# A change to a kernel

A Trainium2 kernel in Tile. Each change is traced through the code before it is run; then its result is given, and at the end why.

## The inputs

From the reference program:

~~~python
D_MODEL = 2048
BATCH = 1
SEQ = 256
DEPTH = 1
N_META = 16
BLOCK_Q = 128
D_MIX = D_MODEL
D_ATTN = D_MIX // 2
D_CONV = D_MIX - D_ATTN
ATTN_HEAD_DIM = 128
N_ATTN_HEADS = D_ATTN // ATTN_HEAD_DIM
CONV_GROUP_DIM = 128
N_CONV_GROUPS = D_CONV // CONV_GROUP_DIM
GROUP_DIM = 128
N_GROUPS = D_MIX // GROUP_DIM
CONV_WIDTH = 3
D_FF = -(-8 * D_MODEL // (3 * 256)) * 256
D_IN = 3 * D_ATTN + 3 * D_CONV + N_ATTN_HEADS
EPS = 1e-6
NEG = -1e30
HEAD_DIM = 128
ATTN_WIDTH = D_MODEL // 2
ATTN_HEADS = ATTN_WIDTH // HEAD_DIM
POOL_WIDTH = D_MODEL // 2
POOL_WINDOWS = (2, 4, 8, 16)
POOL_GROUPS = len(POOL_WINDOWS)
POOL_GROUP_WIDTH = POOL_WIDTH // POOL_GROUPS
DILATED_PATTERNS = ((128, 1), (512, 4), (2048, 16))
SUB_BLOCK = 128
D_FF_2 = 4 * D_MODEL
ROPE_THETA = 10000.0
LN_EPS = 1e-5
DEEPNORM_ALPHA = (2.0 * DEPTH) ** 0.25
DEEPNORM_BETA = (8.0 * DEPTH) ** -0.25
IN_WIDTH = 3 * ATTN_WIDTH + POOL_WIDTH + 2 * D_MODEL
_drawn_inputs = setup_inputs
def setup_inputs(seed=0):
    out = dict(first_inputs(seed))
    for name, value in second_inputs(seed + 1).items():
        if name != "x":
            out[name + "_2"] = value
    return out
def setup_inputs(seed=0):
    import zlib
    import numpy as np
    out = dict(_drawn_inputs(seed))
    spreads = {}
    factors = {'out_gain': 3.715,
     'norm_ffn': 5.068,
     'final_norm': 2.877,
     'pool_scale_2': 4.137,
     'ln_mix_b_2': 2.691,
     'ln_ff_b_2': 2.769}
    for name, (base, spread) in spreads.items():
        noise = np.random.default_rng([zlib.crc32(name.encode()), seed]).standard_normal(out[name].shape)
        drawn = base * np.exp(spread * noise) if base else spread * noise
        out[name] = __import__('jax').numpy.asarray(drawn.astype(out[name].dtype))
    for name, factor in factors.items():
        out[name] = (out[name] * factor).astype(out[name].dtype)
    return out
~~~

## The kernel

This version passes the check below. Parts that the changes do not touch are left out, as marked.

~~~python
import numpy as np
from contextlib import ExitStack
import concourse.bass as bass
import concourse.tile as tile
from concourse import mybir
from concourse._compat import with_exitstack
F32 = mybir.dt.float32
F32R = mybir.dt.float32r
I32 = mybir.dt.int32
AF = mybir.ActivationFunctionType
OP = mybir.AluOpType
AX = mybir.AxisListType
PSUM = bass.MemoryType.PSUM
P = 128
D = 2048
KD = D // P
SEQ = 256
META = 16
T1 = SEQ + META
H = 8
DFF = 5632
DFF2 = 8192
EPS = 1e-6
LN_EPS = 1e-5
NEG = -1e30
SCALE = 128.0 ** -0.5
ALPHA = 2.0 ** 0.25
WINDOWS = (2, 4, 8, 16)
TWO_PI = 2.0 * np.pi
C_NMIX, C_CONV, C_GAIN, C_NFFN, C_NFIN, C_PSC, C_LNG, C_LNB, C_BF, N_PAR = (
# ... lines 31 to 33 left out
def _split_2pi():
    parts, rest = [], TWO_PI
    for _ in range(2):
        e = np.floor(np.log2(rest))
        unit = 2.0 ** (e - 11)
# ... lines 39 to 44 left out
def block_kernel(ctx: ExitStack, tc: tile.TileContext, xT, params, cst, invc, msk, positions,
# ... lines 46 to 48 left out
    UK = 2
    wraw = ctx.enter_context(tc.tile_pool(name="wraw", bufs=4))
    whi = ctx.enter_context(tc.tile_pool(name="whi", bufs=4))
    wlo = ctx.enter_context(tc.tile_pool(name="wlo", bufs=4))
    cp = ctx.enter_context(tc.tile_pool(name="cp", bufs=1))
    act = ctx.enter_context(tc.tile_pool(name="act", bufs=14))
    sm = ctx.enter_context(tc.tile_pool(name="sm", bufs=15))
    ev = ctx.enter_context(tc.tile_pool(name="ev", bufs=6))
    tiny = ctx.enter_context(tc.tile_pool(name="tiny", bufs=8))
    psm = ctx.enter_context(tc.tile_pool(name="psm", bufs=5, space=PSUM))
    pss = ctx.enter_context(tc.tile_pool(name="pss", bufs=3, space=PSUM))
    uid = [0]
    def nm(s):
        uid[0] += 1
        return f"{s}_{uid[0]}"
    def big(shape, dt=F32, s="big"):
        return act.tile(shape, dt, tag="act", name=nm(s))
    def small(n=SEQ, s="sm", dt=F32, p=P):
        return sm.tile([p, n], dt, tag="sm", name=nm(s))
    def evac(n=SEQ, s="ev"):
        return ev.tile([P, n], F32, tag="ev", name=nm(s))
    def bank(s="pm"):
        return psm.tile([P, 512], F32, tag="pm", name=nm(s))
# ... lines 72 to 77 stand in the diff
            return S.preload_act_table_set(name)
# ... lines 79 to 113 stand in the diff
        t = evac(s="fb")
        S.copy(t, ps[:, SEQ:])
        V.tensor_add(t, ps[:, :SEQ], t)
        return t
    def split_to(dst, src, n=None):
        S.copy(dst[:, 0], src)
        V.tensor_sub(dst[:, 1], src, dst[:, 0].bitcast(F32))
    def split_scaled(dst, src, g):
        S.activation(dst[:, 0], src, AF.Copy, scale=g)
        V.scalar_tensor_tensor(dst[:, 1], src, g, dst[:, 0].bitcast(F32), op0=OP.mult, op1=OP.subtract)
    def newton_rsqrt(dst, v, n, p=P):
# ... lines 125 to 127 left out
        last = S.activation(r, r, AF.Exp, scale=-0.5)
# ... lines 129 to 131 left out
        V.scalar_tensor_tensor(dst, a, 1.5, r, op0=OP.add, op1=OP.mult)
        return last
    def rsqrt(dst, src, mul, eps, n, p=P):
        v = small(n, "rv", p=p)
        V.tensor_scalar(v, src, mul, eps, op0=OP.mult, op1=OP.add)
        return newton_rsqrt(dst, v, n, p)
    par = cp.tile([P, N_PAR], F32, name="par")
    cs = cp.tile([P, N_CST], F32, name="cs")
    mk = cp.tile([P, N_2], F32, name="mk")
# ... lines 141 to 199 stand in the diff
    V.tensor_copy(ang, pi)
    V.tensor_scalar_mul(ang, ang, cs[:, K_FRQ:K_FRQ + 1])
    MAGIC = 1.5 * 2.0 ** 23
    kk_ = small(s="kk")
    V.tensor_scalar(kk_, ang, float(np.float32(1.0 / TWO_PI)), MAGIC, op0=OP.mult, op1=OP.add)
    V.tensor_scalar_add(kk_, kk_, -MAGIC)
    kh = small(s="kh")
    V.tensor_scalar(kh, kk_, 1.0 / 2048, MAGIC, op0=OP.mult, op1=OP.add)
# ... lines 208 to 210 left out
        for part in (kh, kk_):
# ... lines 212 to 215 left out
    S.activation(cos, ang, AF.Abs)
    V.tensor_scalar(cos, cos, -1.0, float(np.float32(np.pi / 2)), op0=OP.mult, op1=OP.add)
    with tc.issue_after(loaded.ins):
        S.activation(sin, ang, AF.Sin)
        last = S.activation(cos, cos, AF.Sin)
    loaded = tables("natural_log_exp_and_others", last)
    V.tensor_scalar_mul(sin, sin, cs[:, K_SGN:K_SGN + 1])
    for g in range(2):
# ... lines 224 to 293 stand in the diff
        rsqrt(r, pg[:, :SEQ], 1.0 / P, EPS, SEQ)
        V.scalar_tensor_tensor(o, o, par[:, C_GAIN + gi:C_GAIN + gi + 1], r, op0=OP.mult, op1=OP.mult)
        split_to(ys[gi // 4][:, gi % 4], o)
    def heads1():
        for h in range(H):
            ps_ = []
            for i in range(2):
                n = META + (i + 1) * P
                s = side()
                mm(s[:, :n], q1[:, h, i * P:(i + 1) * P], k1[:, h, :n], start=True, stop=False)
                for a in range(2):
                    mm(s[:, :n], sel[:, h], cr[a][:, :n], start=False, stop=(a == 1))
                p = small(T1, "p")[:, :n]
                m0 = M_1 + i * 144
                V.scalar_tensor_tensor(p, s[:, :n], cq[:, i, h:h + 1], mk[:, m0:m0 + n],
                                       op0=OP.add, op1=OP.add)
                mx = tiny.tile([P, 1], F32, tag="t1", name=nm("mx"))
                V.tensor_reduce(mx, p, axis=AX.X, op=OP.max, negate=True)
                l = tiny.tile([P, 1], F32, tag="t1", name=nm("l"))
                S.activation(p, p, AF.Exp, bias=mx, accum_out=l)
                V.reciprocal(l, l)
# ... lines 315 to 321 stand in the diff
                for j in range(i + 1):
                    nc.tensor.transpose(pt[:, j * P:(j + 1) * P], p[:, META + j * P:META + (j + 1) * P], ident)
                nc.tensor.transpose(pt[:META, 2 * P:3 * P], p[:, :META], ident)
                t = small(SEQ, "pT")
# ... lines 326 to 336 stand in the diff
            S.activation(sq, po[:, :SEQ], AF.Square)
# ... lines 338 to 353 stand in the diff
        for f in range(4):
            w = [par[:, C_CONV + j * 8 + g * 4 + f:C_CONV + j * 8 + g * 4 + f + 1] for j in range(3)]
            S.activation(cv[:, f], u[:, f, 0:SEQ], AF.Copy, scale=w[0])
# ... lines 357 to 370 stand in the diff
        else:
            t = evac(s="sq")
            S.activation(t, v, AF.Square)
            V.tensor_add(acc, acc, t)
    def ones_sum(acc):
        p = side()
        mm(p[:, :SEQ], ones, acc, start=True, stop=True)
        return p[:, :SEQ]
    hres = [big([P, 8, SEQ], s="hres") for _ in range(2)]
    hs = []
    nc.gpsimd.dma_start(mk, msk[:, M_2:M_2 + N_2])
    for g in range(4):
        xr = big([P, 4, SEQ], s="xres")
# ... lines 384 to 390 stand in the diff
            hv = hres[j // 8][:, j % 8]
            V.tensor_add(hv, ps[:, :SEQ], t)
# ... lines 393 to 399 stand in the diff
        for g in range(g0, g1):
            gt = big([P, 4, SEQ], s="gt")
            for f, ps in enumerate(ws_group(w_gate, g * 512, hs, KD)):
                t = fold(ps)
                V.tensor_mul(t, t, rs2)
                silu = S.activation(gt[:, f], t, AF.Silu)
            hc = big([P, 4, 2, SEQ], F32R, s="hid")
            hid.append(hc)
            for f, ps in enumerate(ws_group(w_up, g * 512, hs, KD)):
                t = fold(ps)
                V.tensor_mul(t, t, rs2)
                V.tensor_mul(t, t, gt[:, f])
                split_to(hc[:, f], t)
        wd = w_down[g0 * 512:g1 * 512]
        for g in range(4):
            if part == 1:
# ... lines 416 to 422 stand in the diff
                V.tensor_add(t, ps[:, SEQ:], hv)
                V.tensor_add(hv, ps[:, :SEQ], t)
                if part == 1:
                    split_scaled(xc[:, f], hv, par[:, C_NFIN + j:C_NFIN + j + 1])
# ... lines 427 to 481 stand in the diff
        sw = small(s="sw")
        S.copy(sw[0:64], t[64:128])
        S.copy(sw[64:128], t[0:64])
        V.tensor_mul(dst, t, rope[:, a, 0])
        V.tensor_mul(sw, sw, rope[:, a, 1])
        V.tensor_add(dst, dst, sw)
    heads_last = [None]
    def heads2(g, q, k, v):
        for f in range(4):
            ps_ = []
            for i in range(2):
                n = (i + 1) * P
                m0 = i * P
                s = side()
                mm(s[:, :n], q[:, f, i * P:(i + 1) * P], k[:, f, :n], start=True, stop=True)
                s2 = small(s="s2")
                V.tensor_add(s2[:, :n], s[:, :n], mk[:, m0:m0 + n])
                mx = tiny.tile([P, 1], F32, tag="t1", name=nm("mx"))
                V.tensor_reduce(mx, s2[:, :n], axis=AX.X, op=OP.max, negate=True)
                p = small(s="p2")
                with tc.issue_after(loaded.ins):
                    heads_last[0] = S.activation(p[:, :n], s2[:, :n], AF.Exp, bias=mx)
                l = tiny.tile([P, 1], F32, tag="t1", name=nm("l"))
                V.scalar_tensor_tensor(p[:, :n], p[:, :n], 1.0, mk[:, M_CNT - M_2 + m0:M_CNT - M_2 + m0 + n],
                                       op0=OP.mult, op1=OP.mult, accum_out=l)
                V.reciprocal(l, l)
# ... lines 508 to 513 stand in the diff
            nc.tensor.transpose(pt[:, 2 * P:3 * P], ps_[1][:, P:2 * P], ident)
            t0 = small(s="pT0")
            S.copy(t0, pt[:, :2 * P])
            t1 = small(P, "pT1")
            V.tensor_copy(t1, pt[:, 2 * P:3 * P])
            yield
            po = side()
            mm(po[:, :SEQ], v[:, 0, f], t0, start=True, stop=False)
            mm(po[:, P:SEQ], v[:, 1, f], t1, start=False, stop=True)
            d = oa[g][:, f]
# ... lines 524 to 544 stand in the diff
            wh, wl = load_unit(w_in2, k0, UK, 2048 + g * 512)
            for kk in range(UK):
# ... lines 547 to 559 stand in the diff
            V.scalar_tensor_tensor(hv, hv, par[:, C_NFIN + j:C_NFIN + j + 1], rs3a,
# ... lines 561 to 577 stand in the diff
    loaded = tables("natural_log_exp_and_others", last)
    ms = []
    for g in range(4):
        mc = big([P, 4, 2, SEQ], F32R, s="ms")
        ms.append(mc)
        ma = big([P, 4, SEQ], s="ma")
        ga = gates[g // 2][:, g % 2]
        gp = gates[2 + g // 2][:, g % 2]
        for f, ps in enumerate(ws_group(w_ba, g * 512, oa, 8)):
            t = fold(ps)
            V.tensor_mul(ma[:, f], t, ga[:, f])
        for f, ps in enumerate(ws_group(w_bp, g * 512, yp, 8)):
# ... lines 590 to 592 left out
            split_to(mc[:, f], t)
    acc_m = acc
    acc_1, acc_2, m0, d = (rope[:, a // 2, a % 2] for a in range(4))
    def sums(j, hv):
        if j == 0:
            S.copy(acc_1, hv)
            S.activation(acc_2, hv, AF.Square)
            V.tensor_scalar_add(acc_2, acc_2, LN_EPS * D / P)
            return
        t = evac(s="sq")
        S.activation(t, hv, AF.Square)
        if j < KD - 1:
            V.tensor_add(acc_1, acc_1, hv)
            V.tensor_add(acc_2, acc_2, t)
        else:
            for p, v, a in ((p_1, hv, acc_1), (p_2, t, acc_2)):
                mm(p[:, :SEQ], ones, a, start=True, stop=False)
                mm(p[:, :SEQ], ones, v, start=False, stop=True)
    def shift():
        S.activation(m0, ones_sum(acc_m), AF.Copy, scale=1.0 / (8 * P))
        yield
        for j in list(range(8, KD)) + list(range(8)):
            hv = hres[j // 8][:, j % 8]
            V.tensor_sub(hv, hv, m0)
            if j < 8:
                sums(j, hv)
            if j % 4 == 3 or j in (1, 5):
                yield
    p_1 = p_2 = None
# ... lines 622 to 628 stand in the diff
            V.tensor_add(t, ps[:, SEQ:], hv)
            V.tensor_add(hv, ps[:, :SEQ], t)
            if j == 0:
                V.tensor_copy(acc_m, hv)
# ... lines 633 to 644 stand in the diff
    var = small(s="var")
    V.scalar_tensor_tensor(var, p_2[:, :SEQ], 1.0 / D, d2, op0=OP.mult, op1=OP.subtract)
    rs4 = rs1[:, :SEQ]
    newton_rsqrt(rs4, var, SEQ)
    x3s = [big([P, 4, 2, SEQ], F32R, s="x3s") for _ in range(4)]
    for j in range(KD):
# ... lines 651 to 663 stand in the diff
    def finish(i):
        mv = tiny.tile([P, 2], F32, tag="mv", name=nm("mv"))
        V.bn_aggr(mv, stats[i].rearrange("p a b -> p (a b)"))
        r = tiny.tile([P, 1], F32, tag="t1", name=nm("r"))
        rsqrt(r, mv[:, 1:2], 1.0, LN_EPS, 1)
        b = tiny.tile([P, 1], F32, tag="t1", name=nm("b"))
        V.scalar_tensor_tensor(b, mv[:, 0:1], -1.0, r, op0=OP.mult, op1=OP.mult)
        for g in (3, 0, 1, 2):
            y = res[i][:, g]
            s = slice(g * 512, (g + 1) * 512)
            if g == 3:
                S.activation(y, y, AF.Identity, scale=r, bias=b)
                G.tensor_mul(y, y, lng[:, s])
                G.tensor_add(y, y, lnb[:, s])
# ... lines 678 to 684 stand in the diff
            hc = big([P, 4, 2, SEQ], F32R, s="hid2")
            hid.append(hc)
            for f, ps in enumerate(ws_group(w_ff1, g * 512, x3s, KD)):
                t = fold(ps)
# ... lines 689 to 694 stand in the diff
                        j = g * 4 + f
                        nc.tensor.transpose(pt[:, f * P:(f + 1) * P],
                                            hres[j // 8][:, j % 8, i * P:(i + 1) * P], ident)
                    S.activation(res[i][:, g], pt, AF.Copy, scale=ALPHA)
        if part == 1:
            lng = big([P, D], s="lng")
            nc.gpsimd.dma_start(lng, bass.AP(tensor=ln_g.tensor, offset=ln_g.offset, ap=[[0, P], [1, D]]))
            lnb = big([P, D], s="lnb")
            nc.gpsimd.dma_start(lnb, bass.AP(tensor=ln_b.tensor, offset=ln_b.offset, ap=[[0, P], [1, D]]))
        for g in range(4):
            po = [bank() for _ in range(2)]
            end = []
            def products(i, k0, wh, wl):
# ... lines 708 to 716 stand in the diff
                    end.append((k0, wh, wl))
                    continue
                for i in range(2):
                    products(i, k0, wh, wl)
            for i in range(2):
                for unit in end:
                    products(i, *unit)
# ... lines 724 to 728 left out
def _constants():
# ... lines 730 to 749 left out
    invc = np.stack([(1.0 / np.minimum(t, w)).astype(np.float32) for w in WINDOWS])
    return c, m, invc
def kernel(**inputs):
# ... lines 753 to 757 left out
    params = np.zeros((P, N_PAR), np.float32)
# ... lines 759 to 768 left out
    cst, msk, invc = _constants()
# ... lines 770 to 782 left out
    args = [nc.dram_tensor(n, v.shape, mybir.dt.from_np(v.dtype), kind="ExternalInput").ap()
            for n, v in arrays.items()]
    args.append(nc.dram_tensor("out_0", (SEQ, D), F32, kind="ExternalOutput").ap())
# ... lines 786 to 789 left out
~~~

## The check

Each version is built for the chip and then run in the instruction-level simulator with its race detector on. The run must end, and the outputs must be finite and agree with the reference within bounds. A version can fail by a data race, a semaphore race, a deadlock, NaN or inf, wrong values, a read of memory that it has not written, or a refusal by the build. The simulator fills memory that was never written with NaN and refuses most reads of bytes that still belong to an earlier tile. Tile gives a tile its slot at its first write; tiles of one tag take their slots in the order in which the code first writes them, while other ready work may be reordered; a deadlock over slots is found when the kernel is built.

## Change 1, to the kernel above

~~~diff
--- before.py
+++ after.py
@@ -72,6 +72,7 @@
     def side(s="ps"):
         return pss.tile([P, 512], F32, tag="ps", name=nm(s))
     mm = nc.tensor.matmul
+    END = object()
     V, S, G = nc.vector, nc.scalar, nc.gpsimd
     def tables(name, after=None):
         if after is None:
@@ -79,35 +80,50 @@
         with tc.issue_after(after.ins):
             return S.preload_act_table_set(name)
     loaded = tables("natural_log_exp_and_others")
-    def load_unit(w, k0, nk, c0, n=512):
+    lanes = ([], [])
+    newest = [None]
+    def product(*a, **k):
+        newest[0] = mm(*a, **k)
+    def tick():
+        for lane in lanes:
+            while lane:
+                with tc.issue_after(newest[0].ins):
+                    if next(lane[0], END) is not END:
+                        break
+                    lane.pop(0)
+    def drain():
+        while any(lanes):
+            tick()
+    def load_unit(w, k0, nk, c0, n=512, apart=False):
         r = wraw.tile([P, nk, n], F32, tag="wr", name=nm("wr"))
-        nc.sync.dma_start(r, w[k0 * P:(k0 + nk) * P, c0:c0 + n].rearrange("(k p) f -> p k f", p=P))
         h = whi.tile([P, nk, n], F32R, tag="wh", name=nm("wh"))
-        S.copy(h, r)
         lo = wlo.tile([P, nk, n], F32R, tag="wl", name=nm("wl"))
-        V.tensor_sub(lo, r, h.bitcast(F32))
+        src = w[k0 * P:(k0 + nk) * P, c0:c0 + n].rearrange("(k p) f -> p k f", p=P)
+        for k in ([slice(i, i + 1) for i in range(nk)] if apart else [slice(0, nk)]):
+            nc.sync.dma_start(r[:, k], src[:, k])
+            S.copy(h[:, k], r[:, k])
+            V.tensor_sub(lo[:, k], r[:, k], h[:, k].bitcast(F32))
         return h, lo
-    def ws_group(w, c0, xs, K, nf=4, between=None, stagger=False):
-        ps = [bank() for _ in range(nf)]
+    def ws_group(w, c0, xs, K, stagger=0):
+        ps = [bank() for _ in range(4)]
         def products(f, k0, wh, wl):
             for kk in range(UK):
                 k = k0 + kk
                 x = xs[k // 4][:, k % 4]
                 s = slice(f * P, (f + 1) * P)
-                mm(ps[f], wh[:, kk, s], x.rearrange("p a t -> p (a t)"), start=(k == 0), stop=False)
-                mm(ps[f][:, :SEQ], wl[:, kk, s], x[:, 0], start=False, stop=(k == K - 1))
-        tail = []
+                product(ps[f], wh[:, kk, s], x.rearrange("p a t -> p (a t)"), start=(k == 0), stop=False)
+                product(ps[f][:, :SEQ], wl[:, kk, s], x[:, 0], start=False, stop=(k == K - 1))
+        end = []
         for k0 in range(0, K, UK):
-            wh, wl = load_unit(w, k0, UK, c0, nf * P)
-            if stagger and k0 >= K - 3 * UK:
-                tail.append((k0, wh, wl))
+            wh, wl = load_unit(w, k0, UK, c0)
+            if k0 >= K - stagger * UK:
+                end.append((k0, wh, wl))
                 continue
-            for f in range(nf):
+            for f in range(4):
                 products(f, k0, wh, wl)
-            if between is not None:
-                between()
-        for f in range(nf if tail else 0):
-            for unit in tail:
+            tick()
+        for f in range(4 if end else 0):
+            for unit in end:
                 products(f, *unit)
         return ps
     def fold(ps):
@@ -141,59 +157,70 @@
     ident = cs[:, K_ID:K_ID + P]
     ones = cs[:, K_ONE:K_ONE + P]
     xs1 = []
-    nc.sync.dma_start(par, params)
-    for c in range(4):
+    sums1 = []
+    made1 = []
+    def load_x(c):
         xr = big([P, 4, T1], s="xr")
-        if c == 0:
-            for k in range(0, 4, 2):
-                nc.sync.dma_start(xr[:, k:k + 2], xT[k * P:(k + 2) * P, :].rearrange("(k p) t -> p k t", p=P))
-        else:
-            S.dma_start(xr, xT[c * 512:(c + 1) * 512, :].rearrange("(k p) t -> p k t", p=P))
+        for k in range(0, 4, 2 if c == 0 else 4):
+            n = 2 if c == 0 else 4
+            src = xT[(4 * c + k) * P:(4 * c + k + n) * P, :].rearrange("(k p) t -> p k t", p=P)
+            nc.sync.dma_start(xr[:, k:k + n], src)
         xc = big([P, 4, 2, T1], F32R, s="xs")
         for k in range(4):
             split_scaled(xc[:, k], xr[:, k], par[:, C_NMIX + 4 * c + k:C_NMIX + 4 * c + k + 1])
         xs1.append(xc)
+        sq = big([P, 4, T1], s="sq")
+        made = G.tensor_mul(sq, xr, xr)
+        made1.append(made)
         if c == 0:
-            sq0 = big([P, 4, T1], s="sq")
-            made = G.tensor_mul(sq0, xr, xr)
+            sums1.append(sq)
             with tc.issue_after(made.ins):
                 nc.gpsimd.dma_start(cs, cst)
                 nc.gpsimd.dma_start(mk[:, :N_1], msk[:, M_1:M_1 + N_1])
         else:
-            sq = big([P, 4, T1], s="sq")
-            G.tensor_mul(sq, xr, xr)
-            (V if c == 3 else G).tensor_add(sq0, sq0, sq)
-    ssq = small(T1, "ssq")
-    V.tensor_reduce(ssq, sq0.rearrange("p k t -> p t k"), axis=AX.X, op=OP.add)
+            G.tensor_add(sums1[0], sums1[0], sq)
+    nc.sync.dma_start(par, params)
+    load_x(0)
     rs1 = cp.tile([P, T1], F32, name="rs1")
     acc = cp.tile([P, SEQ], F32, name="acc")
     rope = cp.tile([P, 2, 2, SEQ], F32, name="rope")
-    pq = side()
-    mm(pq[:, :T1], ones, ssq, start=True, stop=True)
-    last = rsqrt(rs1, pq[:, :T1], 1.0 / D, EPS, T1)
-    def ws1_group(c0, t0, between=None):
+    def norm1():
+        yield
+        for h in (2, 1):
+            G.tensor_add(sums1[0][:, :h], sums1[0][:, :h], sums1[0][:, h:2 * h])
+        yield
+        yield
+        pq = side()
+        mm(pq[:, :T1], ones, sums1[0][:, 0], start=True, stop=True)
+        last1.append(rsqrt(rs1, pq[:, :T1], 1.0 / D, EPS, T1))
+    last1 = []
+    def ws1_group(c0, t0, first=False):
         n = T1 - t0
         ps = [bank() for _ in range(4)]
         for k0 in range(0, KD, UK):
-            wh, wl = load_unit(w_in, k0, UK, c0)
+            wh, wl = load_unit(w_in, k0, UK, c0, apart=first and k0 == 0)
+            if first and k0 // UK in (0, 2, 3):
+                load_x(len(xs1))
             for f in range(4):
                 for kk in range(UK):
                     k = k0 + kk
                     s = slice(f * P, (f + 1) * P)
                     xh, xl = xs1[k // 4][:, k % 4, 0, t0:], xs1[k // 4][:, k % 4, 1, t0:]
-                    mm(ps[f][:, :n], wh[:, kk, s], xh, start=(k == 0), stop=False)
-                    mm(ps[f][:, :n], wh[:, kk, s], xl, start=False, stop=False)
-                    mm(ps[f][:, :n], wl[:, kk, s], xh, start=False, stop=(k == KD - 1))
-            if between is not None:
-                between()
+                    product(ps[f][:, :n], wh[:, kk, s], xh, start=(k == 0), stop=False)
+                    product(ps[f][:, :n], wh[:, kk, s], xl, start=False, stop=False)
+                    product(ps[f][:, :n], wl[:, kk, s], xh, start=False, stop=(k == KD - 1))
+            if first and k0 == 12:
+                lanes[0].append(norm1())
+            tick()
         return ps
     q1 = big([P, H, SEQ], s="q1")
     k1 = big([P, H, T1], s="k1")
     for g in range(2):
-        for f, ps in enumerate(ws1_group(g * 512, META)):
+        for f, ps in enumerate(ws1_group(g * 512, META, first=(g == 0))):
             V.scalar_tensor_tensor(q1[:, g * 4 + f], ps[:, :SEQ], SCALE, rs1[:, META:],
                                    op0=OP.mult, op1=OP.mult)
-    loaded = tables("trig_and_small", last)
+    drain()
+    loaded = tables("trig_and_small", last1[0])
     pi = small(SEQ, "pi", I32)
     nc.gpsimd.dma_start(pi, bass.AP(tensor=positions.tensor, offset=positions.offset, ap=[[0, P], [1, SEQ]]))
     ang = small(s="ang")
@@ -224,70 +251,78 @@
         for f, ps in enumerate(ws1_group(1024 + g * 512, 0)):
             V.tensor_mul(k1[:, g * 4 + f], ps[:, :T1], rs1)
     wfr = tiny.tile([P, KD, H], F32, tag="wfr", name="wfr", bufs=1)
-    nc.gpsimd.dma_start(wfr, w_in[:, 6144:6152].rearrange("(k p) f -> p k f", p=P))
+    with tc.issue_after(made1[0].ins):
+        nc.gpsimd.dma_start(wfr, w_in[:, 6144:6152].rearrange("(k p) f -> p k f", p=P))
     wf = big([P, KD, P], F32R, s="wf")
     G.memset(wf.bitcast(F32), 0.0)
-    S.copy(wf[:, :, 0:H], wfr)
-    V.tensor_sub(wf[:, :, 32:32 + H], wfr, wf[:, :, 0:H].bitcast(F32))
-    pf = side()
-    for k in range(KD):
-        for a in range(2):
-            mm(pf[:, :T1], wf[:, k], xs1[k // 4][:, k % 4, a], start=(k == 0 and a == 0),
-               stop=(k == KD - 1 and a == 1))
-    f0 = small(T1, "f0", p=H)
-    S.copy(f0, pf[32:32 + H, :T1])
-    f1 = small(T1, "f1", p=H)
-    V.tensor_add(f1, pf[0:H, :T1], f0)
-    V.tensor_mul(f1, f1, rs1[0:H])
-    V.tensor_scalar_add(f1, f1, par[0:H, C_BF:C_BF + 1])
-    fe = small(T1, "fe", p=H)
-    S.activation(fe, f1, AF.Abs)
-    S.activation(fe, fe, AF.Exp, scale=-1.0)
-    fz = small(T1, "fz", p=H)
-    V.tensor_scalar_add(fz, fe, 2.0)
-    V.reciprocal(fz, fz)
-    V.tensor_mul(fz, fz, fe)
-    fz2 = small(T1, "fz2", p=H)
-    V.tensor_mul(fz2, fz, fz)
-    fp = small(T1, "fp", p=H)
-    V.tensor_scalar_mul(fp, fz2, 1.0 / 17)
-    for n in (15, 13, 11, 9, 7, 5, 3):
-        V.scalar_tensor_tensor(fp, fp, 1.0 / n, fz2, op0=OP.add, op1=OP.mult)
-    V.scalar_tensor_tensor(fp, fp, 1.0, fz, op0=OP.add, op1=OP.mult)
-    V.tensor_scalar_mul(fp, fp, 2.0)
-    lf = small(T1, "lf", p=H)
-    V.scalar_tensor_tensor(lf, f1, 0.0, fp, op0=OP.min, op1=OP.subtract)
-    cc = small(T1, "cc", p=H)
-    one8 = small(T1, "one8", p=H)
-    V.memset(one8, 1.0)
-    V.tensor_tensor_scan(cc, one8, lf, 0.0, op0=OP.mult, op1=OP.add)
-    cr = [small(T1, "cr", F32R, p=H) for _ in range(2)]
-    S.activation(cr[0], cc, AF.Copy, scale=-1.0)
-    V.scalar_tensor_tensor(cr[1], cc, -1.0, cr[0].bitcast(F32), op0=OP.mult, op1=OP.subtract)
+    cr = []
     sel = big([H, H, P], F32R, s="sel")
     v1m = cp.tile([META, H, P], F32, name="v1m")
-    S.copy(sel, ident[0:H, 0:H].unsqueeze(2).to_broadcast([H, H, P]))
     cq = cp.tile([P, 2, H], F32, name="cq")
-    for i in range(2):
+    def forget():
+        S.copy(wf[:, :, 0:H], wfr)
+        V.tensor_sub(wf[:, :, 32:32 + H], wfr, wf[:, :, 0:H].bitcast(F32))
+        S.copy(sel, ident[0:H, 0:H].unsqueeze(2).to_broadcast([H, H, P]))
+        yield
+        pf = side()
+        for k in range(KD):
+            for a in range(2):
+                mm(pf[:, :T1], wf[:, k], xs1[k // 4][:, k % 4, a], start=(k == 0 and a == 0),
+                   stop=(k == KD - 1 and a == 1))
+        yield
+        f0 = small(T1, "f0", p=H)
+        S.copy(f0, pf[32:32 + H, :T1])
+        f1 = small(T1, "f1", p=H)
+        V.tensor_add(f1, pf[0:H, :T1], f0)
+        V.tensor_mul(f1, f1, rs1[0:H])
+        V.tensor_scalar_add(f1, f1, par[0:H, C_BF:C_BF + 1])
+        fe = small(T1, "fe", p=H)
+        S.activation(fe, f1, AF.Abs)
+        S.activation(fe, fe, AF.Exp, scale=-1.0)
+        fz = small(T1, "fz", p=H)
+        V.tensor_scalar_add(fz, fe, 2.0)
+        V.reciprocal(fz, fz)
+        V.tensor_mul(fz, fz, fe)
+        fz2 = small(T1, "fz2", p=H)
+        V.tensor_mul(fz2, fz, fz)
+        fp = small(T1, "fp", p=H)
+        V.tensor_scalar_mul(fp, fz2, 1.0 / 17)
+        for n in (15, 13, 11, 9, 7, 5, 3):
+            V.scalar_tensor_tensor(fp, fp, 1.0 / n, fz2, op0=OP.add, op1=OP.mult)
+        V.scalar_tensor_tensor(fp, fp, 1.0, fz, op0=OP.add, op1=OP.mult)
+        V.tensor_scalar_mul(fp, fp, 2.0)
+        lf = small(T1, "lf", p=H)
+        V.scalar_tensor_tensor(lf, f1, 0.0, fp, op0=OP.min, op1=OP.subtract)
+        cc = small(T1, "cc", p=H)
+        one8 = small(T1, "one8", p=H)
+        V.memset(one8, 1.0)
+        V.tensor_tensor_scan(cc, one8, lf, 0.0, op0=OP.mult, op1=OP.add)
+        cr.extend(small(T1, "cr", F32R, p=H) for _ in range(2))
+        S.activation(cr[0], cc, AF.Copy, scale=-1.0)
+        V.scalar_tensor_tensor(cr[1], cc, -1.0, cr[0].bitcast(F32), op0=OP.mult, op1=OP.subtract)
+        for _ in range(4):
+            yield
+        for i in range(2):
+            pt = side()
+            nc.tensor.transpose(pt[:, :H], cc[:, META + i * P:META + (i + 1) * P], ident[0:H, 0:H])
+            V.tensor_copy(cq[:, i], pt[:, :H])
+    lanes[0].append(forget())
+    v1 = big([P, 2, H, P], s="v1")
+    def turn_v(h, vT):
+        yield
         pt = side()
-        nc.tensor.transpose(pt[:, :H], cc[:, META + i * P:META + (i + 1) * P], ident[0:H, 0:H])
-        V.tensor_copy(cq[:, i], pt[:, :H])
-    v1 = big([P, 2, H, P], s="v1")
+        nc.tensor.transpose(pt[:, 0:P], vT[:, META:META + P], ident)
+        nc.tensor.transpose(pt[:, P:2 * P], vT[:, META + P:], ident)
+        nc.tensor.transpose(pt[:META, 2 * P:3 * P], vT[:, 0:META], ident)
+        S.copy(v1[:, :, h], pt[:, :2 * P].rearrange("p (a d) -> p a d", a=2))
+        V.tensor_copy(v1m[:, h], pt[:META, 2 * P:3 * P])
     for g in range(2):
         for f, ps in enumerate(ws1_group(2048 + g * 512, 0)):
-            h = g * 4 + f
             vT = evac(T1, "vT")
             V.tensor_mul(vT, ps[:, :T1], rs1)
-            pt = side()
-            nc.tensor.transpose(pt[:, 0:P], vT[:, META:META + P], ident)
-            nc.tensor.transpose(pt[:, P:2 * P], vT[:, META + P:], ident)
-            nc.tensor.transpose(pt[:META, 2 * P:3 * P], vT[:, 0:META], ident)
-            S.copy(v1[:, :, h], pt[:, :2 * P].rearrange("p (a d) -> p a d", a=2))
-            V.tensor_copy(v1m[:, h], pt[:META, 2 * P:3 * P])
-    ys = [None] * 4
+            lanes[1].append(turn_v(g * 4 + f, vT))
+    ys = [big([P, 4, 2, SEQ], F32R, s="ys") for _ in range(4)]
     def group_norm(o, sq, gi):
-        if ys[gi // 4] is None:
-            ys[gi // 4] = big([P, 4, 2, SEQ], F32R, s="ys")
         pg = side()
         mm(pg[:, :SEQ], ones, sq, start=True, stop=True)
         r = small(s="grs")
@@ -315,7 +350,8 @@
                 V.tensor_scalar_mul(p, p, l)
                 ps_.append(p)
             yield
-            po = side()
+            yield
+            turned = []
             for i in range(2):
                 p = ps_[i]
                 pt = side()
@@ -326,11 +362,15 @@
                 S.copy(t[:, :(i + 1) * P], pt[:, :(i + 1) * P])
                 tm = small(P, "pTm")
                 V.tensor_copy(tm[:META], pt[:META, 2 * P:3 * P])
+                turned.append((t, tm))
+            yield
+            po = side()
+            for i in range(2):
+                t, tm = turned[i]
                 o = po[:, i * P:(i + 1) * P]
                 for j in range(i + 1):
                     mm(o, v1[:, j, h], t[:, j * P:(j + 1) * P], start=(j == 0), stop=False)
                 mm(o, v1m[:, h], tm[:META], start=False, stop=True)
-            yield
             o = small(s="o1")
             S.copy(o, po[:, :SEQ])
             sq = small(s="sq1")
@@ -338,16 +378,19 @@
             yield
             group_norm(o, sq, h)
             yield
-    side_work = heads1()
-    def step():
-        next(side_work, None)
+    lanes[0].append(heads1())
+    def conv_norm(o, gi):
+        sq = small(s="sqc")
+        S.activation(sq, o, AF.Square)
+        yield
+        group_norm(o, sq, gi)
     T2 = SEQ + 2
     for g in range(2):
         gu = big([P, 2, 4, T2], s="gu")
         gc, u = gu[:, 0], gu[:, 1]
-        for f, ps in enumerate(ws1_group(4096 + g * 512, META - 2, step)):
+        for f, ps in enumerate(ws1_group(4096 + g * 512, META - 2)):
             V.tensor_mul(gc[:, f], ps[:, :T2], rs1[:, META - 2:])
-        for f, ps in enumerate(ws1_group(5120 + g * 512, META - 2, step)):
+        for f, ps in enumerate(ws1_group(5120 + g * 512, META - 2)):
             V.tensor_mul(u[:, f], ps[:, :T2], rs1[:, META - 2:])
             V.tensor_mul(u[:, f], u[:, f], gc[:, f])
         cv = gc[:, :, :SEQ]
@@ -357,14 +400,10 @@
             V.scalar_tensor_tensor(cv[:, f], u[:, f, 1:SEQ + 1], w[1], cv[:, f], op0=OP.mult, op1=OP.add)
             V.scalar_tensor_tensor(cv[:, f], u[:, f, 2:SEQ + 2], w[2], cv[:, f], op0=OP.mult, op1=OP.add)
             V.tensor_mul(cv[:, f], cv[:, f], rs1[:, META:])
-        for f, ps in enumerate(ws1_group(3072 + g * 512, META, step)):
-            o = evac(s="oc")
+        for f, ps in enumerate(ws1_group(3072 + g * 512, META)):
+            o = small(s="oc")
             V.tensor_mul(o, ps[:, :SEQ], cv[:, f])
-            sq = small(s="sqc")
-            S.activation(sq, o, AF.Square)
-            group_norm(o, sq, H + g * 4 + f)
-    for _ in side_work:
-        pass
+            lanes[1].append(conv_norm(o, H + g * 4 + f))
     def sum_sq(acc, v, j):
         if j == 0:
             S.activation(acc, v, AF.Square)
@@ -384,7 +423,7 @@
         nc.sync.dma_start(xr, xT[g * 512:(g + 1) * 512, META:].rearrange("(k p) t -> p k t", p=P))
         hc = big([P, 4, 2, SEQ], F32R, s="hs")
         hs.append(hc)
-        for f, ps in enumerate(ws_group(w_out, g * 512, ys, KD, stagger=(g == 3))):
+        for f, ps in enumerate(ws_group(w_out, g * 512, ys, KD, stagger=3 * (g == 3))):
             j = g * 4 + f
             t = evac(s="wo")
             V.tensor_add(t, ps[:, SEQ:], xr[:, f])
@@ -393,7 +432,10 @@
             split_scaled(hc[:, f], hv, par[:, C_NFFN + j:C_NFFN + j + 1])
             sum_sq(acc, hv, j)
     rs2 = rs1[:, :SEQ]
-    rsqrt(rs2, ones_sum(acc), 1.0 / D, EPS, SEQ)
+    def norm2():
+        yield
+        rsqrt(rs2, ones_sum(acc), 1.0 / D, EPS, SEQ)
+    lanes[1].append(norm2())
     x2s = []
     for part, (g0, g1) in enumerate(((0, 6), (6, 11))):
         hid = []
@@ -416,7 +458,7 @@
                 xc = big([P, 4, 2, SEQ], F32R, s="x2s")
                 x2s.append(xc)
             for f, ps in enumerate(ws_group(wd, g * 512, hid, 4 * (g1 - g0),
-                                                 stagger=(part == 1 and g == 3))):
+                                                 stagger=3 * (part == 1 and g == 3))):
                 j = g * 4 + f
                 hv = hres[j // 8][:, j % 8]
                 t = evac(s="wd")
@@ -427,55 +469,68 @@
                     sum_sq(acc, hv, j)
     loaded = tables("natural_log_exp_and_others", silu)
     rs3 = cp.tile([P, SEQ], F32, name="rs3")
-    rsqrt(rs3, ones_sum(acc), 1.0 / D, EPS, SEQ)
     rs3a = cp.tile([P, SEQ], F32, name="rs3a")
-    V.tensor_scalar_mul(rs3a, rs3, ALPHA)
-    pr = side()
-    for i in range(2):
-        mm(pr[:, i:i + 1], acc[:, i * P:(i + 1) * P], ones[:, 0:1], start=True, stop=True)
     rs3t = cp.tile([P, 2], F32, name="rs3t")
-    rsqrt(rs3t, pr[:, 0:2], 1.0 / D, EPS, 2)
-    for a in range(2):
-        V.tensor_mul(rope[:, 1, a], rope[:, 0, a], rs3)
-    for a in range(2):
-        V.tensor_scalar_mul(rope[:, 0, a], rope[:, 1, a], SCALE)
+    def norm3():
+        yield
+        rsqrt(rs3, ones_sum(acc), 1.0 / D, EPS, SEQ)
+        yield
+        V.tensor_scalar_mul(rs3a, rs3, ALPHA)
+        pr = side()
+        for i in range(2):
+            mm(pr[:, i:i + 1], acc[:, i * P:(i + 1) * P], ones[:, 0:1], start=True, stop=True)
+        rsqrt(rs3t, pr[:, 0:2], 1.0 / D, EPS, 2)
+        yield
+        for a in range(2):
+            V.tensor_mul(rope[:, 1, a], rope[:, 0, a], rs3)
+        yield
+        for a in range(2):
+            V.tensor_scalar_mul(rope[:, 0, a], rope[:, 1, a], SCALE)
+    lanes[1].append(norm3())
     yp = [big([P, 4, 2, SEQ], F32R, s="yp") for _ in range(2)]
+    pr_ = big([P, 4, 2, 256], s="pr")
+    nc.sync.dma_start(pr_, w_pool.rearrange("g (k p) f -> p g k f", p=P))
+    ph = big([P, 4, 2, 256], F32R, s="ph")
+    S.copy(ph, pr_)
+    plo = big([P, 4, 2, 256], F32R, s="plo")
+    V.tensor_sub(plo, pr_, ph.bitcast(F32))
+    def pool(pg, u):
+        run = u
+        shift_ = 1
+        while shift_ < WINDOWS[pg]:
+            nx = big([P, 2, SEQ], s="run")
+            S.copy(nx[:, :, :shift_], run[:, :, :shift_])
+            V.tensor_add(nx[:, :, shift_:], run[:, :, shift_:], run[:, :, :SEQ - shift_])
+            run = nx
+            shift_ *= 2
+        iv = small(s="iv")
+        nc.gpsimd.dma_start(iv, bass.AP(tensor=invc.tensor, offset=invc.offset + pg * SEQ, ap=[[0, P], [1, SEQ]]))
+        yield
+        pl = big([P, 2, 2, SEQ], F32R, s="pl")
+        for a in range(2):
+            t = small(s="plt")
+            V.tensor_mul(t, run[:, a], iv)
+            V.tensor_sub(t, t, u[:, a])
+            split_to(pl[:, a], t)
+        yield
+        yield
+        for o in range(2):
+            ps2 = side()
+            s = slice(o * P, (o + 1) * P)
+            for a in range(2):
+                mm(ps2, ph[:, pg, a, s], pl[:, a].rearrange("p a t -> p (a t)"), start=(a == 0), stop=False)
+                mm(ps2[:, :SEQ], plo[:, pg, a, s], pl[:, a, 0], start=False, stop=(a == 1))
+            j = pg * 2 + o
+            t = fold(ps2)
+            split_scaled(yp[j // 4][:, j % 4], t, par[:, C_PSC + j:C_PSC + j + 1])
     for g in range(2):
         for f, ps in enumerate(ws_group(w_in2, 3072 + g * 512, x2s, KD)):
             if f % 2 == 0:
                 u = big([P, 2, SEQ], s="u2")
             t = fold(ps)
             V.tensor_mul(u[:, f % 2], t, rs3)
-            if f % 2 == 0:
-                continue
-            pg = g * 2 + f // 2
-            w = WINDOWS[pg]
-            run = u
-            step_ = 1
-            while step_ < w:
-                nx = big([P, 2, SEQ], s="run")
-                S.copy(nx[:, :, :step_], run[:, :, :step_])
-                V.tensor_add(nx[:, :, step_:], run[:, :, step_:], run[:, :, :SEQ - step_])
-                run = nx
-                step_ *= 2
-            iv = small(s="iv")
-            nc.gpsimd.dma_start(iv, bass.AP(tensor=invc.tensor, offset=invc.offset + pg * SEQ, ap=[[0, P], [1, SEQ]]))
-            pl = big([P, 2, 2, SEQ], F32R, s="pl")
-            for a in range(2):
-                t = small(s="plt")
-                V.tensor_mul(t, run[:, a], iv)
-                V.tensor_sub(t, t, u[:, a])
-                split_to(pl[:, a], t)
-            wh, wl = load_unit(w_pool[pg], 0, 2, 0, 256)
-            for o in range(2):
-                ps2 = side()
-                s = slice(o * P, (o + 1) * P)
-                for a in range(2):
-                    mm(ps2, wh[:, a, s], pl[:, a].rearrange("p a t -> p (a t)"), start=(a == 0), stop=False)
-                    mm(ps2[:, :SEQ], wl[:, a, s], pl[:, a, 0], start=False, stop=(a == 1))
-                j = pg * 2 + o
-                t = fold(ps2)
-                split_scaled(yp[j // 4][:, j % 4], t, par[:, C_PSC + j:C_PSC + j + 1])
+            if f % 2:
+                lanes[0].append(pool(g * 2 + f // 2, u))
     oa = [big([P, 4, 2, SEQ], F32R, s="oa") for _ in range(2)]
     def rotary(dst, ps, a):
         t = fold(ps)
@@ -508,6 +563,7 @@
                 V.tensor_scalar_mul(p[:, :n], p[:, :n], l)
                 ps_.append(p)
             yield
+            yield
             pt = side()
             nc.tensor.transpose(pt[:, 0:P], ps_[0][:, 0:P], ident)
             nc.tensor.transpose(pt[:, P:2 * P], ps_[1][:, 0:P], ident)
@@ -524,21 +580,13 @@
             S.copy(d[:, 0], po[:, :SEQ])
             V.tensor_sub(d[:, 1], po[:, :SEQ], d[:, 0].bitcast(F32))
             yield
-    work = []
-    def step2():
-        while work:
-            try:
-                next(work[0])
-                return
-            except StopIteration:
-                work.pop(0)
     for g in range(2):
         qk = big([P, 2, 4, SEQ], s="qk2")
         q, k = qk[:, 0], qk[:, 1]
         v = big([P, 2, 4, P], s="v2")
-        for f, ps in enumerate(ws_group(w_in2, g * 512, x2s, KD, between=step2)):
+        for f, ps in enumerate(ws_group(w_in2, g * 512, x2s, KD)):
             rotary(q[:, f], ps, 0)
-        for f, ps in enumerate(ws_group(w_in2, 1024 + g * 512, x2s, KD, between=step2)):
+        for f, ps in enumerate(ws_group(w_in2, 1024 + g * 512, x2s, KD)):
             rotary(k[:, f], ps, 1)
         pv = [bank() for _ in range(2)]
         for k0 in range(0, KD, UK):
@@ -547,13 +595,13 @@
                 kq = k0 + kk
                 for i in range(2):
                     x = x2s[kq // 4][:, kq % 4, :, i * P:(i + 1) * P]
-                    mm(pv[i], x[:, 0], wh[:, kk], start=(kq == 0), stop=False)
-                    mm(pv[i], x[:, 0], wl[:, kk], start=False, stop=False)
-                    mm(pv[i], x[:, 1], wh[:, kk], start=False, stop=(kq == KD - 1))
-            step2()
+                    product(pv[i], x[:, 0], wh[:, kk], start=(kq == 0), stop=False)
+                    product(pv[i], x[:, 0], wl[:, kk], start=False, stop=False)
+                    product(pv[i], x[:, 1], wh[:, kk], start=False, stop=(kq == KD - 1))
+            tick()
         for i in range(2):
             S.activation(v[:, i].rearrange("p h d -> p (h d)"), pv[i], AF.Copy, scale=rs3t[:, i:i + 1])
-        work.append(heads2(g, q, k, v))
+        lanes[0].append(heads2(g, q, k, v))
     def residual():
         for j in range(KD):
             hv = hres[j // 8][:, j % 8]
@@ -561,17 +609,16 @@
                                    op0=OP.mult, op1=OP.mult)
             if j % 2:
                 yield
-    work.append(residual())
+    lanes[1].append(residual())
     gates = []
     for g in range(8):
         if g % 2 == 0:
             gt = big([P, 2, 4, SEQ], s="gates")
             gates.append(gt)
-        for f, ps in enumerate(ws_group(w_in2, 4096 + g * 512, x2s, KD, between=step2)):
+        for f, ps in enumerate(ws_group(w_in2, 4096 + g * 512, x2s, KD)):
             t = fold(ps)
             V.tensor_mul(gt[:, g % 2, f], t, rs3)
-    while work:
-        step2()
+    drain()
     with tc.issue_after(heads_last[0].ins):
         for gt in gates:
             last = S.activation(gt, gt, AF.Sigmoid)
@@ -622,7 +669,7 @@
     for g in range(4):
         if g == 3:
             p_1, p_2 = side(), side()
-        for f, ps in enumerate(ws_group(w_out2, g * 512, ms, KD, between=step2, stagger=(g == 3))):
+        for f, ps in enumerate(ws_group(w_out2, g * 512, ms, KD, stagger=3 * (g == 3))):
             j = g * 4 + f
             hv = hres[j // 8][:, j % 8]
             t = evac(s="w2")
@@ -633,12 +680,11 @@
             elif j < 8:
                 V.tensor_add(acc_m, acc_m, hv)
             if j == 7:
-                work.append(shift())
+                lanes[0].append(shift())
             elif j > 7:
                 sums(j, hv)
         if g == 2:
-            while work:
-                step2()
+            drain()
     S.activation(d, p_1[:, :SEQ], AF.Copy, scale=1.0 / D)
     d2 = small(s="d2")
     S.activation(d2, p_1[:, :SEQ], AF.Square, scale=1.0 / D)
@@ -651,13 +697,10 @@
         hv = hres[j // 8][:, j % 8]
         gj, bj = par[:, C_LNG + j:C_LNG + j + 1], par[:, C_LNB + j:C_LNB + j + 1]
         x = x3s[j // 4][:, j % 4]
-        V.tensor_sub(hv, hv, d)
+        (V if j < 3 else G).tensor_sub(hv, hv, d)
         V.scalar_tensor_tensor(hv, hv, gj, rs4, op0=OP.mult, op1=OP.mult)
         S.activation(x[:, 0], hv, AF.Identity, bias=bj)
         V.scalar_tensor_tensor(x[:, 1], hv, bj, x[:, 0].bitcast(F32), op0=OP.add, op1=OP.subtract)
-    for j in range(KD):
-        hv = hres[j // 8][:, j % 8]
-        S.activation(hv, hv, AF.Identity, bias=par[:, C_LNB + j:C_LNB + j + 1])
     res = [big([P, 4, 512], s="res") for _ in range(2)]
     lng = lnb = None
     stats = [cp.tile([P, 4, 6], F32, name=f"st{i}") for i in range(2)]
@@ -678,7 +721,7 @@
             else:
                 V.scalar_tensor_tensor(y, y, mv[:, 0:1], lng[:, s], op0=OP.subtract, op1=OP.mult)
                 V.scalar_tensor_tensor(y, y, r, lnb[:, s], op0=OP.mult, op1=OP.add)
-            nc.sync.dma_start(out[i * P:(i + 1) * P, s], y)
+            (S if g == 3 else nc.sync).dma_start(out[i * P:(i + 1) * P, s], y)
     for part in range(2):
         hid = []
         for g in range(part * 8, part * 8 + 8):
@@ -689,6 +732,9 @@
                 V.scalar_tensor_tensor(t, t, 0.0, t, op0=OP.max, op1=OP.mult)
                 split_to(hc[:, f], t)
             if part == 0 and g < 4:
+                for j in range(g * 4, g * 4 + 4):
+                    hv = hres[j // 8][:, j % 8]
+                    S.activation(hv, hv, AF.Identity, bias=par[:, C_LNB + j:C_LNB + j + 1])
                 for i in range(2):
                     pt = side()
                     for f in range(4):
@@ -708,9 +754,9 @@
                 for kk in range(UK):
                     k = k0 + kk
                     x = hid[k // 4][:, k % 4, :, i * P:(i + 1) * P]
-                    mm(po[i], x[:, 0], wh[:, kk], start=(k == 0), stop=False)
-                    mm(po[i], x[:, 0], wl[:, kk], start=False, stop=False)
-                    mm(po[i], x[:, 1], wh[:, kk], start=False, stop=(k == 31))
+                    product(po[i], x[:, 0], wh[:, kk], start=(k == 0), stop=False)
+                    product(po[i], x[:, 0], wl[:, kk], start=False, stop=False)
+                    product(po[i], x[:, 1], wh[:, kk], start=False, stop=(k == 31))
             for k0 in range(0, 32, UK):
                 wh, wl = load_unit(w_ff2, part * 32 + k0, UK, g * 512)
                 if part == 1 and g == 3 and k0 >= 32 - 4 * UK:
~~~

### Trace

1. The diff in order.
 - `END`, `lanes`, `newest`, `product`, `tick`, `drain`: a generator scheduler that issues work after the newest matmul.
 - `load_unit`: new `apart`, slicing the `wr`/`wh`/`wl` tiles by k.
 - `ws_group`: four `pm` banks, `stagger` as a count, `tick()` per unit.
 - Input load: `load_x(c)`, called partly inside the first `ws1_group`; `sq` sums go to GpSimd; `norm1` writes `rs1` from a lane.
 - `forget`, `turn_v`, `heads1`, `conv_norm` become lane work (tags `sm`, `ps`, `ev`); `ys` is made up front.
 - `norm2`, `norm3`, `pool`, `heads2`, `residual`, `shift` go to lanes; pool weights use three `act` tiles.
 - Tail: GpSimd `tensor_sub`, later bias adds on `hres`, output DMA from ScalarE.

2. `load_unit` with `apart`: nk=2 gives slices 0:1 and 1:2; each is loaded, copied to `h[:, k]`, then subtracted into `lo[:, k]`. Both slices are written before `return h, lo`. Without `apart`, `slice(0, nk)` covers the tile. Every byte the matmuls read has a writer.

3. `load_x` inside the first group. Is some `xs1[c]` indexed before it exists? `load_x(0)` comes before the group. `k0 // UK in (0, 2, 3)` means k0=0, 4, 6, loading c=1, 2, 3. The matmuls index `xs1[k // 4]`: k0=4 needs 1, k0=8 needs 2, k0=12 needs 3. Each is appended earlier in the code, so the index and the data exist. `tick()` at k0=0 finds both lanes empty, so `newest[0].ins` is not touched while None; `product` has run by then in any case.

4. Sums for `norm1`: `sums1[0]` is [P,4,272]; `G.tensor_add` folds h=2 and then h=1, leaving the total in `[:, 0]`. The inputs of the second add come from the first, on the same partitions, and Tile tracks that dependency. Operands are SBUF, so GpSimd is legal; the Trainium skill's PSUM page bars GpSimd only from PSUM.

5. When does `norm1` write `rs1`? It is queued by `if first and k0 == 12: lanes[0].append(norm1())`, immediately before that trip's `tick()`. With `UK = 2` and `KD = 16`, k0 runs 0, 2, ..., 12, 14, so the generator receives two ticks inside this group.
 `tick()` calls `next(lane[0], END)` on each lane that is not empty and breaks on any plain yield, because None is not END.
 - k0=12 tick: `norm1` stops at its first `yield`; nothing is emitted.
 - k0=14 tick: the two GpSimd adds are emitted and it stops at the second `yield`.
 - Third advance: it goes from the second `yield` to the third; nothing is emitted.
 - Fourth advance: `pq`, the `ones` matmul, and `last1.append(rsqrt(rs1, ...))`.
 The group then returns with two advances done and `rs1` unwritten.

6. Who reads `rs1` next? For g=0 the code after `ws1_group(0, META, first=True)` is `V.scalar_tensor_tensor(q1[:, g * 4 + f], ps[:, :SEQ], SCALE, rs1[:, META:], ...)` for f=0..3. Could another writer stand before it? In the old code `rsqrt(rs1, pq[:, :T1], ...)` came before the q1 loop; the diff deletes it. The new code prints only `rs1 = cp.tile([P, T1], F32, name="rs1")`, which is an allocation. No printed line between that and the q1 loop writes it.
 Could `drain()` run first? It stands after the whole `for g in range(2)` loop. Could generator laziness defer the read? `ws1_group` is an ordinary function returning `ps`, so the four reads are traced at once. Could dependency tracking supply the write? Tile takes dependencies from the order of traced accesses; the write traced later becomes a write that follows these reads, not their producer.
 The advances that write it come in g=1: its k0=0 tick is the third and its k0=2 tick the fourth. So q1[:, 0:4] takes its factor from 256 columns per partition that have no earlier writer. The g=1 reads of q1[:, 4:8] do follow the write.

7. Other places, briefly. `forget` has six yields, so advance 7 ends it within the 16 ticks of the v groups; `cr`, `cq` and `sel` exist before `heads1` begins.
 `turn_v` for heads 4..7 ends by the fifth tick of the first conv group; at five yields per head, head 4 starts later than that. At most four `vT` tiles wait beside the six `ev` slots, since the first four turn during g=1.

8. `heads1` reaches its last `group_norm` at advance 40; the six conv groups give 48 ticks. The last four `conv_norm` items end by tick 5 of the first `w_out` group. `ys[3]` is first read at k0=12, after six ticks, so its writes precede the reads. During this overlap the `sm` tiles counted are two `cr`, four `turned`, four `oc`, and one or two norm tiles, below 15.

9. Does `norm2` or `norm3` repeat the fault of step 5? `norm2` writes `rs2` on its second advance, within the eight ticks of the first `w_gate` group and before `V.tensor_mul(t, t, rs2)`. `norm3` needs five advances to finish; the first `w_in2` group gives eight, so `rs3` is written before its read. `rs3t` and `rope` are also ready before their readers. These two close by count, where `norm1` does not.

10. The pool work stands in lane 0 ahead of `heads2`, and `drain()` precedes the use of `yp` and `oa`. The tail's bias adds stay before the transposes that read the same `hres` columns; GpSimd's new `tensor_sub` uses SBUF operands.

11. The lane counts elsewhere close. The fault in steps 5 and 6 lies in traced order, so every schedule has it: the first q1 evacuation reads `rs1` before any write. The expected first failure is a read of memory never written. The NaN fill could make the same fault surface as NaN, and a tile with no slot could stop the build, but both are less direct descriptions.

Verdict before the run: it reads memory that it has not written, or goes out of bounds (chance of passing: 3 in 100).

### Result

The version read memory that it had not written, or went out of bounds.

~~~text
RuntimeError: Attempt to read data for sbuf tensor rs1_106 (id: 12) accessed memory that's uninitialized
~~~

## Trying a fix

Steps 5 and 6 found this fault: `rs1_106` is the tile `rs1`, read by the first q1 evacuation. Queued at `k0 == 12`, `norm1` gets two of four advances. Queuing it at `k0 == 8`, after `load_x(3)` at k0=6, supplies all four and keeps the lane.

~~~diff
--- before.py
+++ after.py
@@ -210,5 +210,5 @@
                     product(ps[f][:, :n], wh[:, kk, s], xl, start=False, stop=False)
                     product(ps[f][:, :n], wl[:, kk, s], xh, start=False, stop=(k == KD - 1))
-            if first and k0 == 12:
+            if first and k0 == 8:
                 lanes[0].append(norm1())
             tick()
~~~

The ticks at k0=8, 10, 12 and 14 give `norm1` its four advances, so `rsqrt` is traced before `ws1_group` returns and `last1[0]` exists. All four chunks are already summed. The `pq` product uses the `ps` tag, outside the four `pm` banks. Left over is a second fault that the first one hid, most likely over slots: the pool work appears to reach all 14 `act` buffers, and the `sm` count rests partly on left-out lines. Chance of passing: 82 in 100.

The patched version passed the check.

The run confirms that the four ticks from `k0 == 8` put the write of `rs1` before its first read; it does not prove the other hunks singly, and the patched version was not run on a chip. The patch cures the fault. It gives up two trips of distance between the last input load and `norm1`. Dropping two of its three `yield` lines would also fit. The forecast's doubt about `sm` rested partly on left-out lines. A deadlock over slots in the failing version could not have been hidden by its first fault: such a deadlock is found when the kernel is built, and that version was built before its read was refused.

## Why change 1 failed

The deciding rule is that Tile takes dependencies from the order in which accesses are traced, so a write traced after a read is ordered behind it and cannot supply it. Here the traced order leaves the first read of `rs1` without a writer, and the check refuses a read of unwritten memory. Before the change, `last = rsqrt(rs1, pq[:, :T1], ...)` stood ahead of the q1 loop and protected it. A chip would be harmed too, by the code alone: heads 0 to 3 would be scaled by whatever those 256 columns held (not run).

The trace in hindsight. Steps 5 and 6 decided the case and hold. Step 11's doubt about NaN or a build refusal is settled: the simulator reported the uninitialized read. Steps 7 to 10 concern work after the first failure, so the simulated run did not test their data order; the build before it had already found no deadlock over slots. The pass of the patched version agrees with their outcome, but it does not test each count. Step 8's tally of `sm` tiles lists only some of them; the pass shows that the slots suffice, not that the tally is complete.

To carry over. When a computation moves into a generator advanced by ticks, count the advances before its write against the ticks left before the first ordinary read of its result. A later `drain()` does not help a read already issued.
